# A change to a kernel

A Trainium2 kernel in Tile. Each change is traced through the code before it is run; then its result is given, and at the end why.

## The inputs

From the reference program:

~~~python
D_MODEL = 2048
BATCH = 1
SEQ = 512
DEPTH = 1
PLE_DIM = 256
A_HEADS = 16
A_KV_GROUPS = 4
A_REP = A_HEADS // A_KV_GROUPS
HEAD_DIM = 64
A_WIDTH = A_HEADS * HEAD_DIM
A_KV_WIDTH = A_KV_GROUPS * HEAD_DIM
CMP_LEN = 32
CMP_STRIDE = 16
CMP_RATIO = CMP_LEN // CMP_STRIDE
SEL_BLOCK = 64
SEL_TOP_N = 16
WINDOW = 512
Q_BLOCK = 128
FORCE_BONUS = 1000.0
B_WIDTH = D_MODEL // 2
B_GROUPS = 8
B_GROUP_DIM = B_WIDTH // B_GROUPS
B_CHUNK = 128
N_BRANCHES = 2
NEG = -1e30
EPS = 1e-6
IN_SPLITS = [A_WIDTH,
             6 * A_KV_WIDTH,
             3 * A_HEADS,
             A_WIDTH,
             2 * B_WIDTH,
             B_WIDTH,
             N_BRANCHES * D_MODEL]
IN_WIDTH = int(sum(IN_SPLITS))
SPLIT_IDX = [int(c) for c in np.cumsum(IN_SPLITS)[:-1]]
kernel_name = "hybrid_nsa_gmlp_gated_block"
_drawn_inputs = setup_inputs
def setup_inputs(seed: int = 0) -> dict:
    key = jax.random.key(seed)
    ks = jax.random.split(key, 24)
    f32 = jnp.float32
    nrm = lambda k, shape, sc: jax.random.normal(k, shape, f32) * sc
    L = DEPTH
    return {
        "x": nrm(ks[0], (BATCH, SEQ, D_MODEL), 1.0),
        "p": nrm(ks[1], (DEPTH, BATCH, SEQ, PLE_DIM), 1.0),
        "norm_g": 1.0 + nrm(ks[2], (L, D_MODEL), 0.05),
        "w_in": nrm(ks[3], (L, D_MODEL, IN_WIDTH), D_MODEL ** -0.5),
        "cmp_pe_k": nrm(ks[4], (L, CMP_LEN, HEAD_DIM), 0.1),
        "cmp_w1_k": nrm(ks[5], (L, CMP_LEN, HEAD_DIM, HEAD_DIM), (CMP_LEN * HEAD_DIM) ** -0.5),
        "cmp_w2_k": nrm(ks[6], (L, HEAD_DIM, HEAD_DIM), HEAD_DIM ** -0.5),
        "cmp_pe_v": nrm(ks[7], (L, CMP_LEN, HEAD_DIM), 0.1),
        "cmp_w1_v": nrm(ks[8], (L, CMP_LEN, HEAD_DIM, HEAD_DIM), (CMP_LEN * HEAD_DIM) ** -0.5),
        "cmp_w2_v": nrm(ks[9], (L, HEAD_DIM, HEAD_DIM), HEAD_DIM ** -0.5),
        "ln_v_g": 1.0 + nrm(ks[10], (L, B_WIDTH), 0.05),
        "ln_v_b": nrm(ks[11], (L, B_WIDTH), 0.02),
        "sgu_w": nrm(ks[12], (L, B_GROUPS, B_CHUNK, B_CHUNK), B_CHUNK ** -0.5),
        "sgu_b": 1.0 + nrm(ks[13], (L, B_GROUPS, B_CHUNK), 0.05),
        "w_up_a": nrm(ks[14], (L, A_WIDTH, D_MODEL), A_WIDTH ** -0.5),
        "w_up_b": nrm(ks[15], (L, B_WIDTH, D_MODEL), B_WIDTH ** -0.5),
        "w_out": nrm(ks[16], (L, D_MODEL, D_MODEL), D_MODEL ** -0.5),
        "w_ple": nrm(ks[17], (L, PLE_DIM, D_MODEL), PLE_DIM ** -0.5),
        "w_ple_gate": nrm(ks[18], (L, D_MODEL, D_MODEL), D_MODEL ** -0.5),
        "final_g": 1.0 + nrm(ks[19], (D_MODEL,), 0.05),
    }
def setup_inputs(seed=0):
    import zlib
    import numpy as np
    out = dict(_drawn_inputs(seed))
    spreads = {}
    factors = {'norm_g': 2.693,
     'cmp_pe_k': 8.0,
     'cmp_w1_k': 4.451,
     'cmp_w2_k': 4.421,
     'cmp_pe_v': 21.044,
     'ln_v_g': 8.0,
     'ln_v_b': 33.621,
     'sgu_b': 6.026}
    for name, (base, spread) in spreads.items():
        noise = np.random.default_rng([zlib.crc32(name.encode()), seed]).standard_normal(out[name].shape)
        drawn = base * np.exp(spread * noise) if base else spread * noise
        out[name] = __import__('jax').numpy.asarray(drawn.astype(out[name].dtype))
    for name, factor in factors.items():
        out[name] = (out[name] * factor).astype(out[name].dtype)
    return out
~~~

## The kernel

This version passes the check below. Parts that the changes do not touch are left out, as marked.

~~~python
import math
from collections import deque
from contextlib import ExitStack
from functools import partial
import numpy as np
import concourse.bass as bass
import concourse.tile as tile
from concourse import mybir
from concourse._compat import with_exitstack
from concourse.masks import make_identity
F32 = mybir.dt.float32
F32R = mybir.dt.float32r
# ... lines 13 to 19 left out
D = 2048
TT = S // P
KT = D // P
# ... lines 23 to 84 left out
def kernel_body(ctx: ExitStack, tc: tile.TileContext, x, p, norm_g, w_in,
# ... lines 86 to 95 left out
    stream = ctx.enter_context(tc.tile_pool(name="stream", bufs=3))
# ... lines 97 to 110 left out
    edge = ctx.enter_context(tc.tile_pool(name="edge", bufs=1, side="right"))
    steps = edge.tile([P, 56], F32, name="pad_r")
    ob_h = acts.tile([P, 8, S], F32R, name="ob_h")
    ob_l = acts.tile([P, 8, S], F32R, name="ob_l")
    actp = ctx.enter_context(tc.tile_pool(name="actp", bufs=1, side="right"))
# ... lines 116 to 141 left out
    def flush():
        todo = list(deferred)
        deferred.clear()
        for f in todo:
            f()
    def high(hi, src, scale=None):
        if scale is None:
            nc.scalar.copy(hi, src)
        else:
            nc.scalar.mul(hi, src, scale)
    def low(hi, lo, src, scale=None):
        if scale is None:
            nc.vector.tensor_tensor(out=lo, in0=src, in1=hi.bitcast(F32), op=ALU.subtract)
        else:
            nc.vector.scalar_tensor_tensor(out=lo, in0=src, scalar=scale, in1=hi.bitcast(F32),
                                           op0=ALU.mult, op1=ALU.subtract)
    def split(hi, lo, src, scale=None, later=False):
        high(hi, src, scale)
        if later:
# ... lines 161 to 164 left out
    background = deque()
    rings = {"raw": 3, "b11": 4, "b12": 4, "T": 9, "x": 9, "a": 9, "c": 9}
    ring_loads = {tag: [] for tag in rings}
    last_sub, before, spots = [], [], {}
# ... lines 169 to 192 left out
    def add_job(job):
# ... lines 194 to 197 left out
        if job.kind == "S":
            half, c2 = job.kt // 2, job.c2
            ld = {}
            if job.sums:
                for p, j in products(job):
                    c, k = {"1": (job.c0, 0), "2": (job.c0, half), "3": (c2, half)}.get(p, (0, 0))
# ... lines 204 to 208 left out
            if job.reload:
                first = [("b11", 0), ("b12", 0)] + [(t, j) for j in range(1, half // 2) for t in ("b12", "b11")]
                for tag, j in first + [(t, j) for t in ("b22", "b11'", "b21") for j in range(half // 2)]:
                    c, k = (job.c0, c2)[tag[2] == "2"], half * (tag[1] == "2") + 2 * j
# ... lines 213 to 219 left out
            groups = [[(tag, j) for j in range(half // 2) for tag in tags] for tags in
# ... lines 221 to 223 left out
            for group in groups:
                for tag, j in group:
                    c, k = (job.c0, c2)[tag[2] == "2"], half * (tag[1] == "2") + 2 * j
# ... lines 227 to 245 left out
    raw, parts = {}, {}
# ... lines 247 to 249 left out
    def load_to(i):
        while state["loads"] <= min(i, len(loads) - 1):
            tag, src, n, cols = loads[state["loads"]]
            if tag == "raw":
                t = stream.tile([P, n, cols], F32, tag="raw", name="raw")
# ... lines 255 to 267 left out
            if tag == "T":
                nc.gpsimd.dma_start(t, wide_weights(jobs[-1], "b11", 4 + state["T"]), accum_op=ALU.add)
# ... lines 270 to 319 left out
    def split_to(i, more=1, lows=True):
# ... lines 321 to 347 left out
        while state["low"] <= min(i, state["high"] - 1):
# ... lines 349 to 369 left out
            if job.wide is not None and k == "6":
                nc.gpsimd.dma_start(raw[ld["b12", n]], wide_weights(job, "b21", n), accum_op=ALU.add)
# ... lines 372 to 380 left out
    def slow_one():
        if slow:
            if state["step"] is not None:
                i = state["step"] = (state["step"] + 1) % 16
                nc.scalar.copy(steps[:, i:i + 1], eps_t)
                nc.gpsimd.tensor_copy(steps[:, 16 + i:17 + i], steps[:, i:i + 1])
            slow.popleft()()
    def pop():
# ... lines 389 to 393 left out
        while state["due"] >= 1:
            state["due"] -= 1
            if background:
                background.popleft()()
# ... lines 398 to 442 left out
    def gemm():
        si = 0
        for job in jobs:
# ... lines 446 to 448 left out
            if job.kind == "S":
                sets = {}
                quad["spare"] = {"o": "g", "g": "o", "s": "o", "t": "o"}[job.banks[0]]
                half = job.kt // 2
# ... lines 453 to 559 left out
    def run_behind():
        todo = list(lows_behind)
        lows_behind.clear()
# ... lines 563 to 577 left out
    def h_chunk(c, temps, homes):
# ... lines 579 to 612 left out
        return [partial(whole, "b", hi_t), partial(whole, "a", lo_t), s1, s2, s3, s4]
# ... lines 614 to 621 left out
    def final_kv(t, c, o, src):
        if o is None:
# ... lines 624 to 626 left out
            nc.scalar.copy(o, src)
        b = 0 if c else 1
        kv_rows[b, t] = o
        split(vt[:, b, t, :, 0:HD], vt[:, b, t, :, HD:], o[:, 256:].rearrange("p (g d) -> p g d", g=GROUPS), later=True)
        if t == 3 and not b or b and t == 1:
            later(partial(turn_k, b, t // 2))
        if t == 3:
            later(lambda: deferred.append(partial(turn_k, b, b)))
    def turn_k(b, hf):
        ps = bank("o", "ps_kt")
# ... lines 637 to 641 left out
        for a in range(2):
            for e in range(2):
                nc.scalar.copy(ob_h[rows[e], kk(b, 2 * a + e), sl], ps[rows[e], a * 256:a * 256 + 256])
        def lows():
# ... lines 646 to 650 left out
            if not b and not hf:
                deferred.append(partial(twin_keys, 0))
# ... lines 653 to 660 left out
    def evac_vcg(ps):
        for t in range(TT):
            nc.scalar.copy(vc_rows["t"][:, t], ps[t][:, :256])
        behind.append(lambda: evac_gates(ps))
    def evac_gates(ps):
        for t in range(TT):
            nc.scalar.activation(gates[:, t], ps[t][:, 256:304], AF.Tanh, scale=0.5)
        deferred.append(lambda: nc.vector.tensor_scalar(
            out=gates.rearrange("p t c -> p (t c)"), in0=gates.rearrange("p t c -> p (t c)"), scalar1=1.0, scalar2=0.5,
            op0=ALU.add, op1=ALU.mult))
    def turn_vc(a):
        ps = bank("s", "ps_vct")
# ... lines 673 to 675 left out
    qs, held = {}, []
    def evac_q(ft):
        def f(ps):
            pair = ring((0, 3, 2)[ft % 3], F32R)
            for hh in range(2):
# ... lines 681 to 686 left out
                (held if state["slot"] in ((2, 3), (4, 3)) else deferred).append(partial(low, q[a], q[b], ps[a], sc))
# ... lines 688 to 696 left out
    def evac_za(ft):
        def f(ps):
            halves = [slice(a, a + 256) for a in (256, 0) if (ft, a) in half_done]
            if halves:
                t = tmp_pool["p"].tile([P, S], F32, tag=tmp_pool["tag"], name="zt", bufs=tmp_pool["n"])
            else:
                t = o32[:, ft]
                half_done.update(((ft, 0), (ft, 256)))
            nc.scalar.activation(t, ps, AF.Tanh, scale=0.5)
            def gate():
                nc.vector.scalar_tensor_tensor(out=t, in0=t, scalar=1.0, in1=ps, op0=ALU.add, op1=ALU.mult)
                for sl in halves:
                    nc.gpsimd.tensor_tensor(out=o32[:, ft, sl], in0=o32[:, ft, sl], in1=t[:, sl], op=ALU.mult)
                if len(halves) == 1:
                    a = 256 - halves[0].start
                    nc.gpsimd.tensor_copy(o32[:, ft, a:a + 256], t[:, a:a + 256])
                    half_done.add((ft, a))
                if halves:
                    o32_complete(ft, len(halves))
            deferred.append(gate)
        return f
    xs, ys = ("g", "g", "s", "s"), ("t", "t", "o", "o")
    zs = "t", "t", "g", "g"
    tok = None
    def evac_c(which, a):
        def f(ps):
            th, tl = (tok[:, :, which, i] for i in range(2))
            src = ps.rearrange("p (n o e) -> p e o n", n=NCMP, o=8)
            halves = slice(0, 64), slice(64, 128)
            part = [(halves[e], halves[r], 2 * a + r, e) for r in range(2) for e in range(2)]
            for dst, srow, g, e in part:
                nc.scalar.copy(th[dst, :, g, :NCMP], src[srow, e])
            def rest(i):
                for dst, srow, g, e in part[2 * i:2 * i + 2]:
                    nc.vector.tensor_tensor(out=tl[dst, :, g, :NCMP], in0=src[srow, e],
                                            in1=th[dst, :, g, :NCMP].bitcast(F32), op=ALU.subtract)
                if not i:
                    lows_behind.append(partial(rest, 1))
            lows_behind.append(partial(rest, 0))
        return f
    pl_in, ple_t = {}, {}
    dram = ctx.enter_context(tc.tile_pool(name="dram", bufs=1, space=bass.MemoryType.DRAM))
    spill = dram.tile([S, D], F32, name="spill")
    o32_dram = dram.tile([P, 8, S], F32, name="o32_d")
    hsum_dram = {p: dram.tile([P, 8, S], F32R, name="hsum" + p) for p in "563"}
    oa_dram = dram.tile([P, 7, 2, 4, 256], F32R, name="oa_d")
    ob_dram = dram.tile([P, 7, 2, 4, 256], F32R, name="ob_d")
    up_sums = [{p: dram.tile([P, 4, 512], F32, name=f"t{p}{i}") for p in "5674"} for i in range(2)]
    h3_dram = dram.tile([P, 8, S], F32R, name="h3_d")
    out_sums = [{p: dram.tile([P, 8, 512], F32, name=f"o{p}{i}") for p in "5674"} for i in range(2)]
    gate_sums = dram.tile([P, 8, 2, 512], F32, name="g7")
    ws_dram = dram.tile([P, 8, P], F32, name="ws_d")
    def evac_ple(cg):
        def f(ps):
# ... lines 751 to 759 stand in the diff
    for cg in range(4):
        job = Job(f"pl{cg}", "N", w_ple, 512 * cg, 512, 2, lambda k: (pl_in["h"][:, k], pl_in["l"][:, k]),
                  evac_ple(cg), (xs, ys)[cg % 2])
        if cg == 0:
            job.per_load = 1
        add_job(job)
    def kc_job(a):
        add_job(Job(f"kc{a}", "T", w_in, C_KV + 128 * a, 128, KT, h_act, evac_c(0, a)))
    kc_job(0)
    add_job(Job("vcg", "N", w_in, ((slice(0, 256), C_KV + 256), (slice(256, 304), C_G)), 304, KT, h_act, evac_vcg,
                ("o", "o", "t", "t")))
    kc_job(1)
    def q_job(ft):
        add_job(Job(f"q{ft}", "T", w_in, C_Q + 128 * ft, 128, KT, h_act, evac_q(ft)))
    def z_job(ft):
        add_job(Job(f"za{ft}", "T", w_in, C_ZA + 128 * ft, 128, KT, h_act, evac_za(ft)))
    phase_b_units = 16 * 14
    u_dram, vn_dram, zb_dram = (dram.tile([S, 1024], F32, name=n) for n in ("u_d", "vn_d", "zb_d"))
    mix = {}
    def block(t, c):
        return slice(t * P, t * P + P), slice(c, c + 512)
    def later(f):
        deferred.append(lambda: deferred.append(f))
    def part_act(p, k, t):
        sl = slice(t * P, t * P + P)
        if p in "124":
            k, sl = k + 8 * (p != "1"), slice(t * P + 256 * (p == "4"), t * P + 256 * (p == "4") + P)
            return act_h(k, sl), act_l(k, sl)
        if p == "7":
            sl = slice(t * P + 256, t * P + 256 + P)
            return act_h(k, sl), act_l(k, sl)
        return sum_part(p, k, sl), sum_part(p, k, slice(t * P + 256, t * P + 256 + P))
    def kv_act(p, k, t):
        if p != "7":
            return part_act(p, k, t)
        return tuple(ob_h[:, k, t * P + o:t * P + o + P] for o in (0, 256))
    def evac_quad(final, place=None, tiles=True, then=None, negate=False):
        keep = {}
        def e(p, ps):
            if p in "156":
                tag, pool, bufs = {"1": ("s1", quad["pool"], 2), "5": ("hi", stream, 4), "6": ("lo", stream, 3)}[p]
                keep[p] = [pool.tile([P, 512], F32, tag=tag, name="keep" + p, bufs=bufs) for _ in range(2)]
                for t in range(2):
                    nc.scalar.copy(keep[p][t], ps[t])
                if then:
                    then(p, keep[p][1])
            elif p in "372":
                other, row, c = {"3": ("6", 0, 512), "7": ("5", 2, 512), "2": ("1", 0, 0)}[p]
                for t in range(2):
                    o = keep[other][t]
                    if place:
                        o = place(row + t, c)
                        if negate and c:
                            nc.vector.scalar_tensor_tensor(out=o, in0=ps[t], scalar=-1.0, in1=keep[other][t],
                                                           op0=ALU.mult, op1=ALU.subtract)
                        else:
                            nc.vector.tensor_tensor(out=o, in0=ps[t], in1=keep[other][t], op=ALU.add)
                        if final:
                            later(lambda o=o: final(o, o))
                        continue
                    if then and p == "7":
                        copy = quad["pool"].tile([P, 512], F32, tag="s1", name="copy7", bufs=2)
                        nc.scalar.copy(copy, ps[t])
                        def rest(o=o, t=t, copy=copy):
                            nc.vector.tensor_tensor(out=o, in0=copy, in1=o, op=ALU.add)
                            later(lambda: final(row + t, c, o, o))
                        deferred.append(rest)
                        continue
                    nc.vector.tensor_tensor(out=o, in0=ps[t], in1=o, op=ALU.add)
                    later(lambda o=o, t=t: final(row + t, c, o, o))
                if then:
                    then(p, keep[other][1])
            else:
                for t in range(2):
                    if place:
                        (final or nc.scalar.copy)(place(2 + t, 0), ps[t])
# ... lines 836 to 850 left out
    def final_u(t, c, o, src):
        nc.scalar.activation(o, src, AF.Gelu_apprx_tanh)
        later(lambda: nc.gpsimd.dma_start(u_dram[block(t, c)], o))
    def u_then(p, o):
        if p not in "12":
            return
        nc.scalar.copy(small[:, 73:74], eps_t)
# ... lines 858 to 867 left out
    def final_vn(t, c, o, src):
        nc.scalar.activation(o, src, AF.Gelu_apprx_tanh)
        def rest():
            nc.vector.bn_stats(bst[:, t, c // 512], o)
            nc.gpsimd.dma_start(vn_dram[block(t, c)], o)
        later(rest)
    def final_zb(t, c, o, src):
        g = mix["pool"].tile([P, 512], F32, tag="v", name="g", bufs=2)
        nc.scalar.activation(g, src, AF.Tanh, scale=0.5)
        def rest():
            nc.vector.scalar_tensor_tensor(out=o, in0=g, scalar=1.0, in1=src, op0=ALU.add, op1=ALU.mult)
            nc.gpsimd.dma_start(zb_dram[block(t, c)], o)
        deferred.append(rest)
# ... lines 881 to 886 left out
    gate_dram = [dram.tile([S, D], F32, name=f"gate{n}") for n in range(2)]
# ... lines 888 to 892 left out
    for q, (c, n) in enumerate(((0, 0), (0, 1), (1024, 0), (1024, 1))):
        add_job(Job(f"m{q}", "S", w_in, C_M + D * n + c, 512, KT, part_act, evac_quad(final_gate(n, c)),
# ... lines 895 to 908 left out
    def gate_a(cg, t):
        o = parts_of["h"][cg][:, t]
        nc.vector.scalar_tensor_tensor(out=o, in0=parts_of["l"][cg][:, t], scalar=1.0, in1=o,
                                       op0=ALU.add, op1=ALU.mult)
    def final_up(i):
        def f(t, c, o, src):
            g, m = (parts_of[n][2 * i + c // 512] for n in "lh")
            nc.vector.scalar_tensor_tensor(out=g[:, t], in0=g[:, t], scalar=1.0, in1=src, op0=ALU.add, op1=ALU.mult)
            if not c:
                f = lambda: add(m[:, t], m[:, t], g[:, t])
                for _ in range(i * (1 + t // 2)):
                    f = partial(deferred.append, f)
                deferred.append(f)
            elif t % 2:
                nc.gpsimd.dma_start(m[:, t - 1:t + 1], g[:, t - 1:t + 1], accum_op=ALU.add)
        return f
    for i in range(2):
        add_job(Job(f"ua{i}", "S", w_up_a, 1024 * i, 512, 8, slot_act(oa_slot), evac_quad(None, lambda t, c, i=i: place_up_a(t, 1024 * i + c), negate=True),
                    (("o", "t", "s"), ("g", "t", "s"))[i]))
    for i in range(2):
        add_job(Job(f"ub{i}", "S", w_up_b, 1024 * i, 512, 8, slot_act(ob_slot), evac_quad(final_up(i), tiles=False),
                    (("o", "t", "s"), ("g", "t", "s"))[i], sums=up_sums[i]))
    x_tiles = {}
    x2_dram = dram.tile([S, D], F32, name="x2_d")
    x2t_dram = dram.tile([P, 2, 4, S], F32R, name="x2t_d")
    s3x_dram = dram.tile([P, 2, 8, 256], F32R, name="s3x_d")
    def add_x(cg, t, src):
        o = x_tiles[cg][t]
        nc.vector.tensor_tensor(out=o, in0=o, in1=src, op=ALU.add if cg in (0, 3) else ALU.subtract)
    def evac_out(p, ps):
        added = {"1": 0, "2": 0, "7": 2, "4": 2, "6": 2}.get(p)
        negated = {"1": 0, "7": 2, "5": 2, "3": 0}.get(p)
        for t in range(2 if negated is not None else 0):
            o = stream.tile([P, 512], F32, tag="hi", name="term", bufs=4)
            nc.scalar.mul(o, ps[t], -1.0)
            nc.gpsimd.dma_start(x2_dram[block(negated + t, 512)], o, accum_op=ALU.add)
        for t in range(2 if added is not None else 0):
            add_x(0, added + t, ps[t])
        if p == "4":
            later(lambda: store_x2(0))
    add_job(Job("wo0", "S", w_out, 0, 512, KT, part_act, evac_out, ("t", "g", "s", "o"), order=LATE, bank_of=LATE_BANK,
                sums=out_sums[0]))
    add_job(Job("wo2", "S", w_out, 1536, 512, KT, part_act,
                evac_quad(lambda t, c, o, src: add_x(2 if c else 3, t, src), tiles=False), ("o", "t", "s"), c2=1024,
                sums=out_sums[1]))
    f_tiles, x2_tiles, sg_tiles = {}, {}, {}
    ss = small[:, 48:64].rearrange("p (t c) -> p t c", t=TT)
    def place(tag, dtype):
        return actp.tile([P, 4, S], dtype, tag=tag, name="p_" + tag)
    homes = {}
    def home(p, c):
        return homes[p, c].rearrange("p a s -> p (a s)").rearrange("p (h k s) -> p h k s", h=2, k=4)
    def gate_act(p, k, t):
        sl = slice(t * P, t * P + P)
        return tuple(home(p, k // 4)[:, i, k % 4, sl] for i in range(2))
    row_tiles = {}
    def wide_rows(name):
# ... lines 966 to 974 stand in the diff
            return wide_rows(n + q)[:, t]
        def tanh():
# ... lines 977 to 989 stand in the diff
                tag, pool, n = ("s1", quad["pool"], 2) if p == "6" and cb else ("lo", stream, 3) if p == "6" else ("hi", stream, 4)
                o = keeps[p, cb, t] = pool.tile([P, 512], F32, tag=tag, name="keep" + p, bufs=n)
                nc.scalar.copy(o, ps[t])
            return
        if p in "137":
            q, other = {"1": "a2", "3": "b6", "7": "c5"}[p]
# ... lines 996 to 1002 stand in the diff
    def finish_last(t, cb, ps):
        cols = slice(512 * cb, 512 * cb + 512)
        x2, ple = (wide_rows(n)[:, t, cols] for n in ("xd", "pled"))
        sg = stream.tile([P, 512], F32, tag="hi", name="sg", bufs=4)
        nc.scalar.activation(sg, ps, AF.Tanh, scale=0.5)
        def add_on():
            ple_add(x2, ple, sg)
            nc.scalar.activation(sg, x2, AF.Square, scale=D ** -0.5, accum_out=ss[:, 2 + t, 2 * cb:2 * cb + 1])
        if cb:
            add_on()
        else:
            deferred.append(add_on)
    rest = small[:, 64:68]
    half_power = small[:, 76:78]
    nc.gpsimd.memset(half_power, -0.5)
    def mean_to(t, n):
        r = rest[:, t:t + n]
        nc.vector.tensor_reduce(out=r, in_=ss[:, t:t + n, 0:2], axis=AX.X, op=ALU.add)
        nc.vector.tensor_scalar(out=r, in0=r, scalar1=EPS, scalar2=None, op0=ALU.add)
    def root(o):
        nc.gpsimd.tensor_tensor(out=o, in0=o, in1=half_power[:, :o.shape[1]], op=ALU.pow)
    def put_row(t, half):
        o, r = wide_rows("x" + "ab"[half])[:, t], rest[:, t:t + 1]
        if half:
            nc.vector.scalar_tensor_tensor(out=o, in0=o, scalar=r, in1=f_tiles["fg"][:, 1024:], op0=ALU.mult, op1=ALU.mult)
        else:
            nc.scalar.mul(o, o, r)
        nc.sync.dma_start(out[t * P:t * P + P, 1024 * half:1024 * half + 1024], o)
    def weigh_rows(q, t, cols=slice(1024)):
        sl = wide_rows("x" + q)[:, t, cols]
        g = 1024 * quads[q][1]
        nc.vector.tensor_tensor(out=sl, in0=sl, in1=f_tiles["fg"][:, g:g + cols.stop], op=ALU.mult)
    def end_row(ps, t):
        row = 2 + t
        rs = rest[:, row:row + 1]
        mean_to(row, 1)
        finish_last(t, 1, ps)
        last, second = t == 1, slice(512, 1024)
        xc, xd = wide_rows("xc")[:, t], wide_rows("xd")[:, t]
        o = stream.tile([P, 512], F32, tag="lo", name="weighed", bufs=3) if last else xd[:, second]
        if last:
            nc.vector.tensor_tensor(out=o, in0=xd[:, second], in1=f_tiles["fg"][:, second], op=ALU.mult)
        nc.vector.tensor_tensor(out=rs, in0=rs, in1=ss[:, row, 2:3], op=ALU.add)
        root(rs)
        def place(c, n):
            return out[row * P:row * P + P, c:c + n]
        if last:
            nc.scalar.mul(xd[:, :512], xd[:, :512], rs)
            nc.scalar.dma_start(place(0, 512), xd[:, :512])
        def finish(o, c):
            if last:
                nc.vector.tensor_scalar(out=o, in0=o, scalar1=rs, scalar2=None, op0=ALU.mult)
            else:
                g = f_tiles["fg"][:, c:c + o.shape[1]]
                nc.vector.scalar_tensor_tensor(out=o, in0=o, scalar=rs, in1=g, op0=ALU.mult, op1=ALU.mult)
            nc.sync.dma_start(place(c, o.shape[1]), o)
        if last:
            finish(xc, 1024)
            finish(o, 512)
# ... lines 1062 to 1068 stand in the diff
    run = gemm()
    with tc.tile_pool(name="xin", bufs=4, side="right") as xin:
        xt = [xin.tile([P, D], F32, tag="xt", name=f"xt{t}") for t in range(TT)]
        pl_in["out"] = xin.tile([P, 4, TT, 512], F32, name="ple", bufs=1)
        p_nat = xin.tile([P, TT, 256], F32, name="p_nat", bufs=1)
        pl_in["h"], pl_in["l"] = ob_h[:, 0:2], ob_l[:, 0:2]
        sq = ob_h[:, 4:8].rearrange("p f t -> p (f t)")
        g_row = xin.tile([P, P], F32, name="g_row", bufs=1)
        nc.gpsimd.memset(g_row, 0.0)
        g_col = xin.tile([P, KT], F32, name="g_col", bufs=1)
        st = xin.tile([P, TT, 2], F32, name="st", bufs=1)
        order = xin.tile([P, 1], F32, name="order", bufs=1)
        nc.sync.dma_start(p_nat, p.rearrange("(t p) c -> p t c", p=P))
        nc.gpsimd.dma_start(g_row[:KT], norm_g.rearrange("(k p) -> k p", p=P))
        load_to(2)
        for t in range(TT):
            nc.sync.dma_start(xt[t], x[t * P:t * P + P])
            if t in (1, 2):
                load_to(2 + t)
        spin = bank("o", "ps_spin")
        def keep_busy(n):
            for _ in range(n):
                nc.tensor.matmul(spin[:, :P], ident, ident, start=True, stop=True)
        def stats(t):
            nc.scalar.activation(sq, xt[t], AF.Square, accum_out=st[:, t, 0:1])
            nc.scalar.activation(st[:, t, 1:2], st[:, t, 0:1], AF.Sqrt, bias=eps_t, scale=1.0 / D)
        def scale(t):
            nc.vector.reciprocal(st[:, t, 0:1], st[:, t, 1:2])
            nc.vector.tensor_scalar(out=xt[t], in0=xt[t], scalar1=st[:, t, 0:1], scalar2=None, op0=ALU.mult)
        banks = {}
        def turn(k):
            b = banks[k] = bank("ssggssttoossttoo"[k], "ps_x")
            for t in range(TT):
                nc.tensor.transpose(b[:, t * P:t * P + P], xt[t][:, k * P:k * P + P], ident)
        def turned(k):
            split(act_h(k), act_l(k), banks[k], g_col[:, k:k + 1])
        keep_busy(8)
        state["more"] = 0
        for j in range(2):
            b = bank("t", "ps_p")
            for t in range(TT):
                nc.tensor.transpose(b[:, t * P:t * P + P], p_nat[:, t, j * P:j * P + P], ident)
            if j == 0:
                for t in range(2):
                    nc.vector.tensor_copy(pl_in["h"][:, j, t * P:t * P + P], b[:, t * P:t * P + P])
                split_to(j, 0)
                nc.scalar.copy(pl_in["h"][:, j, 2 * P:], b[:, 2 * P:])
                low(pl_in["h"][:, j], pl_in["l"][:, j], b)
            else:
                split(pl_in["h"][:, j], pl_in["l"][:, j], b)
                split_to(j, 0)
# ... lines 1120 to 1160 left out
    quad["ring"] = ph_r.enter_context(tc.tile_pool(name="ring", bufs=1))
    def weight_sum(job, q, p, first, second):
        ks = slice(2 * q, 2 * q + 2)
        o = job.sums[p][:, ks]
        def of(name):
            if name in job.sums:
                return job.sums[name][:, ks]
            return weights(job, ks.start + job.kt // 2 * (name[1] == "2"), 2, job.c2 if name[2] == "2" else job.c0)
        return [lambda: nc.gpsimd.dma_start(o, of(first)),
                lambda: nc.gpsimd.dma_start(o, of(second), accum_op=ALU.add)]
    slow.extend(lambda r=slice(t * P, t * P + P): nc.gpsimd.dma_start(x2_dram[r, 512:1024], x[r, 512:1024]) for t in range(TT))
    summed = [j for j in jobs if j.sums]
    for group in (summed[0:2], summed[2:3], summed[3:4]):
        for p, first, second in (("5", "b12", "b11"), ("7", "b22", "b12"), ("6", "7", "b11"), ("4", "6", "b21")):
            chains = [weight_sum(job, q, p, first, second) for job in group for q in range(job.kt // 4)]
            for step in range(2):
                slow.extend(c[step] for c in chains)
    gate_parts = [("b22", "b12", u) for u in range(8)]
    for n in range(2):
        slow.extend(lambda i=i, u=q[2], name=q[n], kw={"accum_op": ALU.add} if n else {}:
# ... lines 1181 to 1196 left out
    with tc.tile_pool(name="cmp", bufs=1) as cmp:
# ... lines 1198 to 1219 left out
        for c in range(4):
            background.extend(h_chunk(c, lambda: [o32[:, i].rearrange("p (a t) -> p a t", a=2) for i in range(4)],
                                      {"5": ob_h, "6": ob_l, "3": vt_flat}))
            if c == 1:
                background.extend(lambda n=n, c=c: split(*(w1t[i][n][:, :, c.start // 8 ^ n] for i in "hl"), w1r[n][:, c])
                                  for n in range(2) for c in (slice(0, 8), slice(8, 16)))
        background.append(lambda: [state.update(pops=0.5), background.extend(
            stores["3"] + stores["6"])])
        for _ in range(5):
            background.popleft()()
# ... lines 1230 to 1233 left out
        for n in range(2):
            src = b[:, n * NCMP:(n + 1) * NCMP].rearrange("p (s o e) -> p e o s", s=2, o=8)
            for e, rows in enumerate((slice(0, 64), slice(64, 128))):
                h, l = (tok[rows, :, n, i, 0, NCMP:] for i in range(2))
                high(h, src[rows, e])
                deferred.append(partial(low, h, l, src[rows, e]))
# ... lines 1240 to 1253 left out
        for n, (rows, other) in enumerate(sides):
            for m in range(8):
# ... lines 1256 to 1260 left out
                if m == 7:
                    nc.tensor.matmul(hid[n][:, :2 * width], wh, both, start=False, stop=True)
                    nc.scalar.copy(moved_b[rows], hid[n][other, :2 * width])
                    nc.scalar.copy(moved_a[rows], hid[n][rows, width:2 * width])
                if m % 4 == 3:
                    fill(1)
        quad["b12"].append(partial(ring, 2, F32))
# ... lines 1268 to 1279 left out
        nc.scalar.activation(t, y, AF.Tanh, scale=0.5)
        nc.vector.scalar_tensor_tensor(out=y, in0=t, scalar=1.0, in1=y, op0=ALU.add, op1=ALU.mult)
        for r in range(4):
            nc.vector.tensor_scalar(out=h[:, :, r], in0=y, scalar1=0.5, scalar2=None, op0=ALU.mult)
# ... lines 1284 to 1301 left out
    quad["pool"] = ph_x.enter_context(tc.tile_pool(name="quad0", bufs=1))
    load_next()
    finish("kv")
    assert not background
# ... lines 1306 to 1324 left out
    slots = []
# ... lines 1326 to 1329 left out
    def scores(s):
# ... lines 1331 to 1347 left out
        for hh, o in enumerate(outs):
            h = 2 * ft + hh
            pt = att.tile([P, S], F32, tag="prob", name="prob", bufs=6)
            for j in range(len(br)):
                nc.vector.tensor_tensor_reduce(
                    out=pt[:, j * n:j * n + n], in0=o[:, j], in1=b0[:, 512 - n:], scale=-SLOPE[h], scalar=3.0e38,
                    op0=ALU.add, op1=ALU.min, accum_out=st[:, 0, j, hh:hh + 1])
            pts.append(pt)
        def exps():
            for hh in range(2):
                for j in range(len(br)):
                    sl = pts[hh][:, j * n:j * n + n]
                    nc.scalar.activation(sl, sl, AF.Exp, bias=st[:, 0, j, hh:hh + 1], scale=-1.0,
                                         accum_out=st[:, 1, j, hh:hh + 1])
# ... lines 1362 to 1364 left out
    def weigh(s):
# ... lines 1366 to 1369 left out
        for hh in range(2):
            for j in range(nb):
                sl = pts[hh][:, j * n:j * n + n]
                gate = 16 * (1 + br[j]) + 2 * ft + hh
                nc.vector.tensor_scalar(out=sl, in0=sl, scalar1=st[:, 1, j, hh:hh + 1],
                                        scalar2=gates[:, i, gate:gate + 1], op0=ALU.mult, op1=ALU.mult)
# ... lines 1376 to 1386 left out
    def transpose_probs(s, bi):
# ... lines 1388 to 1399 left out
        split(hi[:, :w], lo[:, :w], b[:, :w], later=True)
# ... lines 1401 to 1417 left out
    def fold(ft, hf):
# ... lines 1419 to 1424 left out
        nc.scalar.copy(t[0:64], o[64:128, :, 0])
        nc.scalar.copy(t[64:128], o[0:64, :, 1])
        def add():
# ... lines 1428 to 1430 left out
            if gated:
                nc.gpsimd.tensor_tensor(out=dst, in0=dst, in1=tf, op=ALU.mult)
# ... lines 1433 to 1437 left out
    def cmp_scores(g, a):
# ... lines 1439 to 1445 left out
        nc.scalar.copy(t[halves[a], 0], b[halves[1 - a]])
        if a:
            nc.scalar.copy(t[halves[a], 1], b[halves[a]])
        deferred.append(partial(add, t[halves[a], 0], t[halves[a], 0], t[halves[a], 1] if a else b[halves[a]]))
# ... lines 1450 to 1457 left out
    def cmp_softmax(g):
# ... lines 1459 to 1463 left out
        nc.scalar.copy(c, b.rearrange("p (i r n) -> p i r n", i=TT, r=4))
# ... lines 1465 to 1475 left out
    def cmp_weigh(g):
# ... lines 1477 to 1479 left out
        nc.vector.tensor_tensor(out=st[:, 1], in0=st[:, 0], in1=gates[:, :, 4 * g:4 * g + 4], op=ALU.mult)
        nc.gpsimd.tensor_tensor(out=c, in0=c, in1=st[:, 1].unsqueeze(3).to_broadcast([P, TT, 4, NCMP]), op=ALU.mult)
        nc.gpsimd.tensor_tensor(out=c[:, 0], in0=c[:, 0], in1=cm.unsqueeze(1).to_broadcast([P, 4, NCMP]), op=ALU.mult)
    def cmp_transpose(g):
# ... lines 1484 to 1488 left out
        nc.scalar.copy(t, b)
# ... lines 1490 to 1494 left out
    def cmp_values(ft):
# ... lines 1496 to 1499 left out
        nc.scalar.copy(t, b)
# ... lines 1501 to 1508 left out
    for f, u in zip((partial(cmp_scores, a=0), partial(cmp_scores, a=1), cmp_softmax), (3, 1, 4)):
# ... lines 1510 to 1518 left out
    for s in range(n + 3):
# ... lines 1520 to 1556 left out
        for at, e in enumerate(events):
# ... lines 1558 to 1560 left out
            if e[0] not in off_pe:
# ... lines 1562 to 1564 left out
                lent.clear()
# ... lines 1566 to 1568 left out
        if s % 6 == 5:
            for f in held:
                f()
            held.clear()
# ... lines 1573 to 1576 left out
    quad["pool"] = ph_q.enter_context(tc.tile_pool(name="quad", bufs=1))
# ... lines 1578 to 1597 left out
    def put_steps(w, c, dst, scale, negated=False):
        def put(n, tags, places, sl=slice(0, 512)):
            def f():
# ... lines 1601 to 1607 left out
                def rest():
# ... lines 1609 to 1612 left out
                deferred.append(rest)
# ... lines 1614 to 1618 left out
        def sums_24():
            f1, f2 = w["1"], w["2"]
            for o, x in ((f1, f2[:, hi_t]), (f2, f2[:, lo_t])):
                if negated:
                    nc.vector.scalar_tensor_tensor(out=o[:, lo_t], in0=x, scalar=-1.0, in1=f1[:, lo_t],
                                                   op0=ALU.mult, op1=ALU.subtract)
# ... lines 1625 to 1627 left out
    def oa_chunk(c):
# ... lines 1629 to 1634 left out
        return ([load] + 5 * [nothing] + [put("2", ("g0", "g1"), (5, 6))] + 3 * [nothing]
                + [put("1", ("g0",), (0,), lo_t), sums_13, sums_24, put("1", ("g1",), (2, 4)), nothing, put("2", ("g0",), (3, 1))])
    def nothing():
# ... lines 1638 to 1640 left out
    def merged_sums():
# ... lines 1642 to 1644 left out
        def parts(hi, lo, src, scale=None):
            high(hi, src, scale)
            deferred.append(lambda: low(hi, lo, src, scale))
        def whole(k, b, scale):
# ... lines 1649 to 1651 left out
            nc.scalar.mul(wholes[c][:, :, k % 2], b.rearrange("p (h t) -> p h t", h=2), scale)
        def first(k, b, scale):
            o = wholes[(k - 8) // 2][:, 1, k % 2]
            deferred.append(lambda: nc.vector.scalar_tensor_tensor(out=o, in0=b[:, hi_t], scalar=scale, in1=o,
                                                                   op0=ALU.mult, op1=ALU.subtract))
# ... lines 1657 to 1670 left out
        def parts_of_sum(p, at, scale=None):
# ... lines 1672 to 1676 left out
        for c in range(4):
            for f, piece in ((second, 9 + c),
                             (parts_of_sum("6", 3, -1.0), 10 + c), (parts_of_sum("5", 2), 14 + c), (fourth, 18 + c),
                             (parts_of_sum("3", 2), 20 + c)):
                plan[piece].append(partial(f, c))
# ... lines 1682 to 1705 left out
    for hf in range(2):
# ... lines 1707 to 1709 left out
        nc.vector.tensor_tensor(out=ws[hf], in0=b.rearrange("p (g t) -> p g t", g=4),
                                in1=tri.unsqueeze(1).to_broadcast([P, 4, P]), op=ALU.mult)
        nc.gpsimd.dma_start(ws_dram[:, 4 * hf:4 * hf + 4], ws[hf])
        fill(4)
    for c in range(4):
        background.extend(oa_chunk(c))
# ... lines 1716 to 1719 left out
    assert not background
    finish("zb")
    assert not background
    def aggregate():
# ... lines 1724 to 1727 left out
        nc.vector.scalar_tensor_tensor(out=shift, in0=mv[:, :, 0], scalar=-1.0, in1=sd, op0=ALU.mult, op1=ALU.mult)
    def group(g, both):
# ... lines 1730 to 1742 left out
        def second():
            grab("z", zb_dram, "g1", 1)
            w["h"] = mix["pool"].tile([P, TT, P], F32R, tag="v", name="mix_h", bufs=2)
            nc.scalar.copy(w["h"], w["v"])
# ... lines 1747 to 1751 left out
        def affine():
            w["p"] = stream.tile([P, 2, P], F32R, tag="hi", name="mix_p", bufs=4)
            nc.scalar.copy(w["p"][:, 0], w["w"])
            for i, op in enumerate((ALU.mult, ALU.add)):
                nc.vector.tensor_tensor(out=w["v"], in0=w["v"], in1=w["n"][:, i].unsqueeze(1).to_broadcast([P, TT, P]), op=op)
            nc.vector.tensor_tensor(out=w["p"][:, 1], in0=w["w"], in1=w["p"][:, 0].bitcast(F32), op=ALU.subtract)
        def spatial():
# ... lines 1759 to 1761 left out
            def gate():
                u, z = (w[n].rearrange("p t c -> p (t c)") for n in "uz")
                nc.vector.scalar_tensor_tensor(out=u, in0=b, scalar=sgu_bt[:, g:g + 1], in1=u, op0=ALU.add, op1=ALU.mult)
                nc.vector.tensor_tensor(out=u, in0=u, in1=z, op=ALU.mult)
            deferred.append(gate)
        def turn():
# ... lines 1768 to 1770 left out
            def keep():
# ... lines 1772 to 1775 left out
                nc.scalar.mul(o, b, 0.5)
            deferred.append(keep)
        return [first, slow_one, nothing, slow_one, normal, nothing if g < 4 else slow_one, affine, second,
                slow_one, nothing, spatial, slow_one, nothing, turn]
    def group_pair(c):
# ... lines 1781 to 1785 left out
        return (group(c, both) + group(c + 4, both) + [nothing, put("2", ("g0", "g1"), (5, 6)), nothing, nothing,
                put("1", ("v",), (0,), lo_t), sums_13, sums_put, nothing, put("2", ("g1",), (3, 1)), nothing])
    background.append(aggregate)
    for c in range(4):
        background.extend(group_pair(c))
# ... lines 1791 to 1799 left out
    load_oa, load_ob = partial(load_slot, oa_slot, oa_dram), partial(load_slot, ob_slot, ob_dram)
# ... lines 1801 to 1808 left out
    assert not background and not slow
# ... lines 1810 to 1819 left out
    def gates_a(cgs):
        background.extend(lambda cg=cg, t=t: gate_a(cg, t) for cg in cgs for t in range(TT))
# ... lines 1822 to 1834 left out
    assert not background
# ... lines 1836 to 1843 left out
    def turn_merged(i, banks, fills, each):
        fills = list(fills)
        for cg in (2 * i + 1, 2 * i):
# ... lines 1847 to 1849 left out
            for j in (0, 2):
# ... lines 1851 to 1864 left out
                for e, b in enumerate(pair):
                    begin = len(deferred)
                    split(act_h(k + e, sl), act_l(k + e, sl), b[:, sl], scale, later=True)
                    begin = begin if e else len(deferred)
                    each(k + e, b, scale)
                    if i and cg % 2:
                        again = deferred[begin:]
                        deferred[begin:] = [partial(deferred.extend, again)]
                fill(fills.pop(0))
    finish("ub0")
    assert not background
# ... lines 1876 to 1880 left out
    background.extend(sevens)
# ... lines 1882 to 1892 left out
    def turn_x2(cg, banks, units, each=None):
        for j in (0, 2):
# ... lines 1895 to 1901 left out
            for i, b in enumerate(pair):
                nc.scalar.copy(w[:, i], b)
# ... lines 1904 to 1933 left out
    def sum_6(c):
        a = whole[0, c]
        o = a[:, :, hi_t]
        nc.vector.scalar_tensor_tensor(out=o, in0=o, scalar=-1.0, in1=a[:, :, lo_t], op0=ALU.mult, op1=ALU.subtract)
        parts_at("6", c, o)
    def sum_3(c):
        o = whole[0, c][:, :, hi_t]
        nc.vector.scalar_tensor_tensor(out=o, in0=o, scalar=-1.0, in1=whole[1, c][:, :, lo_t], op0=ALU.mult, op1=ALU.subtract)
        parts_at("3", c, o)
    def tasks(f, *cs):
        background.extend(partial(f, c) for c in cs)
    load_x(0, new_x())
    background.extend(plan)
# ... lines 1947 to 1949 left out
    assert not background
# ... lines 1951 to 1971 left out
    assert not background
# ... lines 1973 to 1976 left out
    def load_rows(q, tag, t):
        top, half = quads[q]
        row_tiles[tag + q] = t
        for i in range(2):
            r, c = slice((2 * top + i) * P, (2 * top + i) * P + P), slice(1024 * half, 1024 * half + 1024)
            nc.gpsimd.dma_start(wide_rows(tag + q)[:, i], (x2_dram if tag == "x" else spill)[r, c])
    def last_quarter():
        store_x2(3)
        def each(j, pair):
            for i, b in enumerate(pair):
                for p, t in (("2", lo_t), ("4", hi_t)):
                    v = home(p, 1)
                    split(v[:, 0, j + i], v[:, 1, j + i], b[:, t], later=True)
        turn_x2(3, "os", (4, 4), each)
    def tail_parts(pair):
        pg.tails.extend((ob_h[:, 2 * j:2 * j + 2], ring(j, F32R)) for j in pair)
        ld = subs[-1][3]
        background.extend(lambda j=j: parts_later(*pg.tails[j], raw[ld["b12", 2 * j + 1]]) for j in pair)
    def open_spot(tag, *tiles):
        for t in tiles:
            spots.setdefault(tag, deque()).extend(t[:, i:i + 2] for i in range(0, t.shape[1], 2))
        load_next()
    def at_unit(n):
        if n == 0:
            open_spot("x", new_x())
        if n == 2:
            homes["2", 1], homes["4", 1] = place("h1", F32R), place("l1", F32R)
            homes["5", 1], homes["6", 1] = place("h2", F32R), place("l2", F32R)
            homes["3", 1], homes["7", 1] = place("h3", F32R), place("l3", F32R)
            last_quarter()
            return 2
        if n == 5:
            open_spot("x", new_s4(1, F32))
            for f in (third_sum, sum_5, sum_6, sum_3):
                tasks(f, 2, 3)
            homes["7", 0] = ob_l[:, 0:4]
            for i in range(2):
                nc.gpsimd.dma_start(home("7", 0)[:, i], s3x_dram[:, i, 0:4])
        if n == 8:
            open_spot("T", place("h0", F32))
        if n == 11:
            load_rows("a", "x", new_x())
            open_spot("T", new_s4(1, F32))
        if n == 14:
            assert not background
            open_spot("a", *(ring(i, F32) for i in range(4)))
            row_tiles["sga"] = place("h1", F32)
        if n == 16:
            load_rows("a", "ple", place("l0", F32))
        if n == 24:
            fg = f_tiles["fg"] = place("h1", F32).rearrange("p a s -> p (a s)")
            nc.gpsimd.dma_start(fg, bass.AP(tensor=final_g.tensor, offset=final_g.offset, ap=[[0, P], [1, D]]))
        if n == 26:
            row_tiles["sgb"] = place("h2", F32)
        if n in (28, 30):
            weigh_rows("a", n // 2 % 2)
        if n == 31:
            load_rows("b", "ple", place("l0", F32))
        if n in (32, 35, 41, 44):
            tail_parts(((n - 30) // 4,))
        if n in (32, 34):
            open_spot("c", ring(2 + n // 34, F32))
        if n == 36:
            load_rows("b", "x", new_s4(0, F32))
        if n == 38:
            open_spot("c", ob_h[:, 4:8].bitcast(F32))
        if n == 41:
            load_rows("c", "x", place("h3", F32))
# ... lines 2045 to 2066 stand in the diff
    ph_r.close()
_INS = ["x", "p", "norm_g", "w_in", "cmp_pe_k", "cmp_w1_k", "cmp_w2_k", "cmp_pe_v", "cmp_w1_v", "cmp_w2_v",
        "ln_v_g", "ln_v_b", "sgu_w", "sgu_b", "w_up_a", "w_up_b", "w_out", "w_ple", "w_ple_gate", "final_g"]
_OUTS = [((1, 512, 2048), "float32")]
def kernel(**inputs):
    import concourse.bacc as _bacc
    from concourse.bass_utils import run_bass_kernel_spmd as _run
    nc = _bacc.Bacc("TRN2", target_bir_lowering=False, num_devices=1)
    arrays, args = {}, []
    for name in _INS:
        a = np.ascontiguousarray(inputs[name])
        arrays[f"in_{name}_dram"] = a
        args.append(nc.dram_tensor(f"in_{name}_dram", a.shape, mybir.dt.from_np(a.dtype), kind="ExternalInput").ap())
    for i, (shape, dtype) in enumerate(_OUTS):
        dt = mybir.dt.from_np(np.dtype(dtype))
        args.append(nc.dram_tensor(f"out_{i}_dram", shape, dt, kind="ExternalOutput").ap())
    with tile.TileContext(nc) as tc:
        kernel_body(tc, *args)
    r = _run(nc, [arrays], core_ids=[0])
    return r.results[0]["out_0_dram"]
~~~

## The check

Each version is built for the chip and then run in the instruction-level simulator with its race detector on. The run must end, and the outputs must be finite and agree with the reference within bounds. A version can fail by a data race, a semaphore race, a deadlock, NaN or inf, wrong values, a read of memory that it has not written, or a refusal by the build. The simulator fills memory that was never written with NaN and refuses most reads of bytes that still belong to an earlier tile. Tile gives a tile its slot at its first write; tiles of one tag take their slots in the order in which the code first writes them, while other ready work may be reordered; a deadlock over slots is found when the kernel is built.

## Change 1, to the kernel above

~~~diff
--- before.py
+++ after.py
@@ -751,9 +751,9 @@
             o = pl_in["out"][:, cg]
             for t in ((0, 1, 2, 3), (2, 3, 0, 1))[cg % 4 == 2]:
                 if "dddd dddd aaaa adad".split()[cg][t] == "a":
-                    nc.scalar.copy(o[:, t], ps[t])
+                    nc.scalar.mul(o[:, t], ps[t], 0.5)
                 else:
-                    nc.vector.tensor_copy(o[:, t], ps[t])
+                    nc.vector.tensor_scalar(out=o[:, t], in0=ps[t], scalar1=0.5, scalar2=None, op0=ALU.mult)
         return f
     def spilled(cg):
         return spill[:, 512 * cg:512 * cg + 512].rearrange("(t p) c -> p t c", p=P)
@@ -966,9 +966,9 @@
         return row_tiles[name].rearrange("p a s -> p (a s)").rearrange("p (t c) -> p t c", t=2)
     def ple_add(x2, ple, sg):
         nc.vector.scalar_tensor_tensor(out=sg, in0=sg, scalar=1.0, in1=ple, op0=ALU.add, op1=ALU.mult)
-        nc.vector.scalar_tensor_tensor(out=x2, in0=sg, scalar=0.5, in1=x2, op0=ALU.mult, op1=ALU.add)
+        nc.vector.tensor_tensor(out=x2, in0=sg, in1=x2, op=ALU.add)
     quads = {"a": (0, 0), "b": (0, 1), "c": (1, 1), "d": (1, 0)}
-    keeps = {}
+    keeps, squares = {}, []
     def finish_rows(q):
         top, half = quads[q]
         def of(n, t):
@@ -977,13 +977,17 @@
             for t in range(2):
                 nc.scalar.activation(of("sg", t), of("sg", t), AF.Tanh, scale=-0.5 if half else 0.5)
         def squares(t):
-            nc.scalar.activation(of("sg", t), of("x", t), AF.Square, scale=D ** -0.5, accum_out=ss[:, 2 * top + t, half:half + 1])
+            nc.scalar.activation(of("sg" if q == "a" else "ple", t), of("x", t), AF.Square, scale=D ** -0.5, accum_out=ss[:, 2 * top + t, half:half + 1])
         def times(t):
             nc.vector.scalar_tensor_tensor(out=of("sg", t), in0=of("sg", t), scalar=1.0, in1=of("ple", t), op0=ALU.add, op1=ALU.mult)
+            if q != "a":
+                nc.gpsimd.dma_start(of("x", t), of("sg", t), accum_op=ALU.add)
         def add_on(t):
-            nc.vector.scalar_tensor_tensor(out=of("x", t), in0=of("sg", t), scalar=0.5, in1=of("x", t), op0=ALU.mult, op1=ALU.add)
-            later(lambda: squares(t))
-        return [tanh] + [partial(f, t) for t in range(2) for f in (times, add_on)]
+            nc.vector.tensor_tensor(out=of("x", t), in0=of("sg", t), in1=of("x", t), op=ALU.add)
+            later(partial(squares, t))
+        if q == "a":
+            return [nothing] * 4 + [tanh] + [partial(f, t) for t in range(2) for f in (times, add_on)]
+        return [tanh] + [partial(f, t) for f in (times, squares) for t in range(2)]
     def evac_wide(p, ps, cb):
         if p in "256":
             for t in range(2):
@@ -996,7 +1000,9 @@
             for t in range(2):
                 nc.vector.tensor_tensor(out=wide_rows("sg" + q)[:, t, 512 * cb:512 * cb + 512], in0=ps[t], in1=keeps[other, cb, t], op=ALU.add)
             if cb:
-                background.extend([nothing] * (4 * (q == "a")) + finish_rows(q))
+                steps = finish_rows(q)
+                background.extend(steps if q == "a" else steps[:3])
+                squares.extend(steps[3:])
             return
         for t in range(2):
             finish_last(t, 0, ps[t])
@@ -1062,7 +1068,6 @@
         else:
             for o, c in ((xd[:, :512], 0), (xc, 1024), (o, 512)):
                 background.append(partial(finish, o, c))
-            background.extend(partial(put_row, t, 1) for t in range(2))
     pg = Job("pg", "S", w_ple_gate, 0, 512, KT, gate_act, evac_wide, (("o", "s"), ("t", "g")), order=WIDE, bank_of=WIDE_BANK, wide=gate_sums)
     pg.tail, pg.tails = end_row, []
     add_job(pg)
@@ -2045,22 +2050,26 @@
         if n == 43:
             load_rows("c", "ple", place("l2", F32))
         if n == 45:
+            row_tiles["sgc"] = place("h2", F32)
+        if n == 46:
+            background.extend(squares)
+            squares.clear()
+        if n == 48:
+            mean_to(0, 2)
+            root(rest[:, 0:2])
             load_rows("d", "x", place("l0", F32))
-            row_tiles["sgc"] = place("h2", F32)
-        if n == 47:
-            mean_to(0, 2)
-        if n == 48:
-            root(rest[:, 0:2])
             load_rows("d", "ple", place("l3", F32))
-        if n in (49, 51):
-            put_row(n // 51, 0)
+        if n in (49, 50):
+            put_row(n % 2, 0)
+        if n == 51:
+            put_row(0, 1)
         return 1
     n = 0
     while n < 52:
         step = at_unit(n)
         fill(4 if step == 1 else 0)
         n += step
-    background.extend(partial(weigh_rows, q, 1, slice(n)) for q, n in (("d", 512), ("c", 1024)))
+    background.extend([partial(weigh_rows, "d", 1, slice(512)), partial(put_row, 1, 1), nothing, nothing, *squares, partial(weigh_rows, "c", 1)])
     finish("pg")
     probe(nc, [bank(b, "ps_z") for b in "ot"], ob_h, f_tiles["fg"], ident)
     ph_q.close()
~~~

### Trace

1. Hunks in order.
 - `evac_ple`: scales PSUM by 0.5 on its way into `pl_in["out"]`.
 - `ple_add`: drops the 0.5 and becomes a plain add.
 - `keeps, squares = {}, []`: a new outer list.
 - `finish_rows`: for b and c the add to x becomes a SWDGE accumulate, and the Square result goes to the ple tile; a keeps its vector add, without the 0.5.
 - `evac_wide`: splits the step list in two.
 - `end_row`: loses both `put_row(t, 1)` entries.
 - `at_unit`: sgc stays at 45, squares run at 46, mean, root and both d loads at 48, rows go out at 49 to 51.
 - The background list before `finish("pg")` grows.

2. Scaling. Old: x + 0.5·(tanh+1)·ple. New: the spilled ple is 0.5·ple, and x + (tanh+1)·(0.5·ple) is equal up to exact powers of two. Does every reader of the spilled value lose its 0.5? The printed readers go through `load_rows(..., "ple", ...)`: `times`, followed by `add_on` or the DMA, and `ple_add` in `finish_last`. All three lost it. In `evac_ple` each of the four t is written once in either branch. ScalarE `mul` and VectorE `tensor_scalar` with a PSUM source and fp32 SBUF output are legal. The scale agrees on all four quarters.

3. Names. Inside `finish_rows`, `def squares(t)` shadows the outer list, and `partial(squares, t)` takes the function. `evac_wide` has no local `squares`, so `squares.extend(steps[3:])` reaches the list, as does `squares.clear()`. `steps` becomes local to `evac_wide` and is assigned before it is read. `nothing` was already used from `evac_wide` and exists when it is called. No name is unbound.

4. Step lists. For q = b: `[tanh, times0, times1, squares0, squares1]`; `steps[:3]` goes to background, `steps[3:]` to the list. For q = a: four nothings, tanh, times0, add_on0, times1, add_on1, with squares still through `later`. Nothing is lost or doubled here.

5. The accumulate DMA. `nc.gpsimd.dma_start(of("x", t), of("sg", t), accum_op=ALU.add)` reads sg just written by VectorE and adds into x, loaded by an earlier DMA. Accumulation requires SWDGE, and the issuer is gpsimd. The DMA page warns that accumulates lose concurrent writes unless the earlier completion is waited for. Both operands are tile slices, so the framework inserts the waits: x load before accumulate, accumulate before Square. The t = 0 and t = 1 slices are disjoint bytes. Dtype is fp32 on both sides, so there is no cast.

6. Square's new output. `of("ple", t)` is overwritten after `times(t)` read it. For b, ple is in `l0` and nothing reads it later. For c, it is in `l2`; likewise. Why move it off sg? At 45 `row_tiles["sgc"] = place("h2")` takes the slot of sgb once c's first evacuation writes it. With deferred b squares, writing sgb would be a later use of the old tile, and sgc's first write would have to wait for it. The ple target avoids exactly that.

7. The same question for `l0`. The d rows' x now takes `l0` with its first write at n = 48; formerly at 45. The b squares write pleb in `l0`; they enter background at n = 46. Fills at n = 46 and n = 47 give eight fill pieces. Ahead of them can be `parts_later` from n = 44 and leftovers. Two squares need to be popped before 48. The rate sits in `pop`, whose deciding lines are left out. The value current at this stage is not printed. The order holds if the queue is short, which the printed entries suggest.

8. `mean_to(0, 2)` at 48 reads `ss[:, 0:2, 0:2]`. Column 0 comes from a, whose squares are much earlier. Column 1 comes from the b squares, the same condition as step 7. `root(rest[:, 0:2])` follows directly on GpSimd, SBUF operands only, and the tile dependency on `rest` orders it. The order in program text is right.

9. Row outputs. n = 49: `put_row(1, 0)`. n = 50: `put_row(0, 0)`. n = 51: `put_row(0, 1)`. The background supplies `put_row(1, 1)`. Together these are four distinct blocks, each once; the removed pair from `end_row` covered the same two b rows. `put_row(., 1)` reads fg, written at 24, and xb after its accumulate. The half 0 rows were weighed at n = 28 (t = 0) and n = 30 (t = 1).

10. d loads. `finish_last(t, 0, ...)` reads xd and pled together. Pled was already loaded at 48 in the passing code, and xd is now loaded just before it at 48. A use between 45 and 48 would have raised a missing pled key formerly, so the first read is behind both. The `l3` tile is unchanged.

11. Are c's squares in the list when `*squares` is expanded after n = 51? If c's evacuation came later, the squares would never be queued. In the old text `weigh_rows("c", 1)` was queued at that very point, and it had to follow c's `add_on` in the FIFO; otherwise fg would scale x without its ple term and the values would be wrong. So c's second column block is evacuated before the expansion. The cb = 0 half needs `row_tiles["sgc"]` from 45, so c is not complete before that. If it completed before 46, the squares would simply be queued behind their `times`. Both placements are covered.

12. Order against weighing: the list runs `weigh d`, `put_row(1, 1)`, two nothings, the two squares, then `weigh c`. Square of xc row t = 1 comes before its multiplication by fg, as the norm needs. `partial(weigh_rows, "c", 1)` takes the default slice of 1024 and equals the old `slice(1024)`.

13. `end_row` for t = 0 calls `mean_to(2, 1)`, reading `ss[:, 2, 0:2]`; column 1 is c's square 0, the fifth item of the list. Are five pops available between n = 52 and that call? Before, c's squares came sooner through `later`. The number of units in the tail and the pop rate are in left-out lines. If the rate is too low, an unwritten or stale statistic is read. The two deliberate nothings ahead suggest slack, which is not proof. Square 1 and `weigh c` need only precede `end_row` for t = 1. This stays the open risk.

14. Semaphores and deadlock. The tile framework generates all waits. The new slot orders are `l0` for xd after pleb and `h2` for sgc after sgb. Each new tile's first write is a traced instruction after the last traced use of the old one, given step 7. No cycle between `l0` and `l3` appears, since the d loads depend only on earlier squares and on older uses.

15. Weighing. Arithmetic, coverage of output blocks, operand legality and tile lifetimes agree. The riskiest new access is `mean_to` in `end_row` on c's squares, and next the b squares against `l0`; the list order `*squares` before `weigh_rows("c", 1)` closes the value side, while the pop rate cannot be read. The forecast is a pass, with an unwritten statistic read as the main alternative.

Verdict before the run: it passes the check (chance of passing: 75 in 100).

### Result

The version deadlocked.

~~~text
DeadlockException: Deadlock detected!
Tile raw_13273 (needed by I-13274, InstDMACopy from kernel.py::265) is waiting for a slot of tag 'raw' (without tag= or offset=, a tile's tag is its name) of pool 'stream' (bufs=3); all of that tag's slots are held by raw_12943, raw_12945, raw_12947.
Tile p_h1_13138 (needed by I-13139, InstDMACopy from kernel.py::2033) is waiting for a slot of tag 'h1' of pool 'actp' (bufs=1); all of that tag's slots are held by p_h1_12949.
If the tiles on a line above must be live at the same time, raise bufs= for their tag or give some of them another tag.
  line 2092, in kernel: with tile.TileContext(nc) as tc:
~~~

## Trying a fix

The second line says that `p_h1_13138`, needed by the copy at line 2033, waits for `h1` while `p_h1_12949` holds its one slot. Counting printed lines, that copy is the `fg` load at n = 24, so the holder is `sga` from n = 14. `squares.extend(steps[3:])` also runs for q = a, whose nine steps already went to `background`. It queues six again: a nothing, `tanh`, `times`, `add_on`, `times`, `add_on`, replayed from n = 46. `sga` is thus used after `fg` must take its slot. The `raw_13273` line, with `raw_12943`, `raw_12945` and `raw_12947`, is likely the weight stream stalled behind this. A repair must keep a's steps out of `squares`. That line is the place: slicing a's list elsewhere would lose needed work.

~~~diff
--- before.py
+++ after.py
@@ -1003,5 +1003,5 @@
                 steps = finish_rows(q)
                 background.extend(steps if q == "a" else steps[:3])
-                squares.extend(steps[3:])
+                squares.extend([] if q == "a" else steps[3:])
             return
         for t in range(2):
~~~

With the guard, a's steps run once, the last use of `sga` does not depend on the `fg` load, and `h1` can change hands. The queue at n = 46 shrinks from eight entries to b's two squares, which helps them precede `mean_to(0, 2)` and the `l0` load at n = 48. No tile or space is added. The remaining risk is the left-out pop rate, there and before `end_row` reads c's statistic, which weighs little. Chance of passing: 88 in 100.

The patched version passed the check.

The pass confirms that keeping a's steps out of `squares` ends the deadlock, and no second fault showed; the patched version was not run on a chip. The patch cures the fault for the check. It gives up nothing: b's and c's deferred squares and every other hunk stay, though none was tested alone. `finish_rows` could equally return its deferred part separately, empty for a. The stalled weight stream and the pop rate were guesses at left-out lines.

## Why change 1 failed

The rule, from the stated slot order, is that a successor in a one-slot tag can be written only after every use of the old tile, so a use of the old tile that depends on the successor's first write closes a cycle; a later use in the code that neither depends on it nor is held behind it by a fixed order on its engine may still be moved ahead. Here `weigh_rows("a", ...)` reads `fg` and writes a's x, and the repeated `add_on` touches both that x and `sga`, so the wait closed into a cycle. Before the change, `finish_rows(q)` went whole and once into `background`. The duplicates would also have added a second, wrong term to a's x.

On a chip. The build stops while the instructions are being ordered, so no program exists and nothing reaches a chip.

The trace in hindsight. The forecast was wrong at step 4. It wrote out a's nine items and b's five, applied `steps[:3]` and `steps[3:]` only to b, and concluded "Nothing is lost or doubled here." The unconditional `squares.extend(steps[3:])` was never run for a, although the conditional stood one line above it. Following `row_tiles["sga"]` past the load of `fg` to n == 46 shows the late use.

Step 7 counted only b's two squares in the list at n == 46; it also held six items of a's. Step 8 called a's statistic long settled, but the duplicated `add_on` would queue `squares` for a once more. Step 14's "No cycle" named `l0` and `l3`, its new slot orders named `l0` and `h2`, and it never looked at `h1`. Its claim that each new tile is first written after the last use of the old one was also false for `l0` in a way it did not consider: the duplicated `times` reads a's ple tile there after `load_rows("b", "ple", place("l0", F32))` at n == 31. Step 15's statement that the tile lifetimes agree was false for the same reason.

The risk left open in step 13, c's squares against `mean_to` in `end_row`, was not the reported fault: the message names slots of `raw` and `h1`.

To carry over. When a change splits a list of deferred steps by slices, apply each slice to the list of every branch that reaches it. For each step that now runs later, check whether its tile's one-slot tag has been given to a successor in between.
